# A change to a kernel

A Trainium2 kernel in raw Bass. Each change is traced through the code before it is run; then its result is given, and at the end why.

## The inputs

From the reference program:

~~~python
D_MODEL = 1024
BATCH = 1
SEQ = 128
DEPTH = 2
DEC_BATCH = 1
DEC_SEQ = 128
PAST_LEN = 128
GRID_W = 64
N_HEADS = 4
QK_NOPE = 128
QK_ROPE = 64
V_DIM = 128
Q_LORA = 384
KV_LORA = 256
POOL_W = 512
POOL_GROUPS = 4
POOL_WINDOWS = (2, 4, 8, 16)
POOL_CH = POOL_W // POOL_GROUPS
D_MIX = N_HEADS * V_DIM + POOL_W
D_IN = Q_LORA + KV_LORA + QK_ROPE + POOL_W
D_FF = 2816
N_EXPERTS = 8
TOP_K = 2
D_FF_EXPERT = 3584
N_DENSE = (DEPTH + 1) // 2
N_MOE = DEPTH // 2
ROPE_BASE = 10000.0
EPS = 1e-6
Q_BLOCK = 128
kernel_name = "hymba_mla_pool_prefix_dit_step"
_drawn_inputs = setup_inputs
def setup_inputs(seed: int = 0) -> dict:
    key = jax.random.key(seed)
    ks = iter(jax.random.split(key, 32))
    f32 = jnp.float32
    def nrm(shape, fan_in, mult=1.0):
        return jax.random.normal(next(ks), shape, f32) * (mult * fan_in ** -0.5)
    def gain(shape):
        return 1.0 + 0.02 * jax.random.normal(next(ks), shape, f32)
    return {
        "x_prompt": jax.random.normal(next(ks), (BATCH, SEQ, D_MODEL), f32),
        "x_sample": jax.random.normal(next(ks), (DEC_BATCH, DEC_SEQ, D_MODEL), f32),
        "c": jax.random.normal(next(ks), (DEC_BATCH, D_MODEL), f32),
        "cache_ckv": jax.random.normal(next(ks), (DEC_BATCH, DEPTH, PAST_LEN, KV_LORA), f32),
        "cache_kpe": jax.random.normal(next(ks), (DEC_BATCH, DEPTH, PAST_LEN, QK_ROPE), f32),
        "c_ctx": jax.random.normal(next(ks), (D_MODEL,), f32),
        "norm1_g": gain((DEPTH, D_MODEL)),
        "norm2_g": gain((DEPTH, D_MODEL)),
        "w_ada": nrm((DEPTH, D_MODEL, 6 * D_MODEL), D_MODEL, 0.5),
        "b_ada": 0.02 * jax.random.normal(next(ks), (DEPTH, 6 * D_MODEL), f32),
        "w_in": nrm((DEPTH, D_MODEL, D_IN), D_MODEL),
        "q_norm_g": gain((DEPTH, Q_LORA)),
        "kv_norm_g": gain((DEPTH, KV_LORA)),
        "w_uq": nrm((DEPTH, Q_LORA, N_HEADS * (QK_NOPE + QK_ROPE)), Q_LORA),
        "w_ukv": nrm((DEPTH, KV_LORA, N_HEADS * (QK_NOPE + V_DIM)), KV_LORA),
        "w_pool": nrm((DEPTH, POOL_GROUPS, POOL_CH, POOL_CH), POOL_CH),
        "pool_scale": gain((DEPTH, POOL_W)),
        "w_out": nrm((DEPTH, D_MIX, D_MODEL), D_MIX),
        "ffn_w_gate": nrm((N_DENSE, D_MODEL, D_FF), D_MODEL),
        "ffn_w_up": nrm((N_DENSE, D_MODEL, D_FF), D_MODEL),
        "ffn_w_down": nrm((N_DENSE, D_FF, D_MODEL), D_FF),
        "moe_w_router": nrm((N_MOE, D_MODEL, N_EXPERTS), D_MODEL),
        "moe_w_gate": nrm((N_MOE, N_EXPERTS, D_MODEL, D_FF_EXPERT), D_MODEL),
        "moe_w_up": nrm((N_MOE, N_EXPERTS, D_MODEL, D_FF_EXPERT), D_MODEL),
        "moe_w_down": nrm((N_MOE, N_EXPERTS, D_FF_EXPERT, D_MODEL), D_FF_EXPERT),
        "final_norm_g": gain((D_MODEL,)),
    }
def setup_inputs(seed=0):
    import zlib
    import numpy as np
    out = dict(_drawn_inputs(seed))
    spreads = {}
    factors = {'cache_kpe': 3.466,
     'norm1_g': 2.874,
     'norm2_g': 3.145,
     'q_norm_g': 7.433,
     'kv_norm_g': 2.89,
     'pool_scale': 5.742,
     'final_norm_g': 2.796}
    for name, (base, spread) in spreads.items():
        noise = np.random.default_rng([zlib.crc32(name.encode()), seed]).standard_normal(out[name].shape)
        drawn = base * np.exp(spread * noise) if base else spread * noise
        out[name] = __import__('jax').numpy.asarray(drawn.astype(out[name].dtype))
    for name, factor in factors.items():
        out[name] = (out[name] * factor).astype(out[name].dtype)
    return out
~~~

## The kernel

This version passes the check below. Parts that the changes do not touch are left out, as marked.

~~~python
import numpy as np
import concourse.bass as bass
from concourse import mybir
from contextlib import ExitStack
D = 1024
T = 128
DEPTH = 2
PAST = 128
GRID_W = 64
NH = 4
NOPE = 128
ROPE = 64
VD = 128
QL = 384
KL = 256
POOL_WINDOWS = (2, 4, 8, 16)
NG = len(POOL_WINDOWS)
POOL_W = 512
FF = 2816
# ... lines 20 to 23 left out
KD = D // 128
# ... lines 25 to 27 left out
ADA = 6 * D
ADA_COLS = 512
ADA_ITEMS = ADA // ADA_COLS
FC = 256
FSTEPS = FF // FC
EC = 512
ESTEPS = FE // EC
SLOTS = 7
SLOT = 2048
PIECE = 1024
PIECES = 7
# ... lines 39 to 43 left out
TP = T + 2 * PAD
C_ID, C_ROT, C_COS, C_SIN, C_TRI, C_IOTA, C_CNT = (128 * i for i in range(7))
C_SEL = C_CNT + NG * 128
C_COLS = C_SEL + 2
V_BADA, V_N1, V_N2 = 0, 96, 112
V_FIN, V_PS, V_QG, V_KG, V_CC, V_C = (128 + i for i in (0, 8, 16, 22, 26, 34))
V_B_ROWS = 42
def constants():
# ... lines 52 to 61 left out
    half = ROPE // 2
# ... lines 63 to 66 left out
    out[:, C_COS:C_COS + 128] = np.tile(np.cos(ang), (2, 1))
    out[:, C_SIN:C_SIN + 128] = np.tile(np.sin(ang), (2, 1))
    out[:, C_TRI:C_TRI + 128] = np.triu(np.ones((128, 128)), 1)
    out[:, C_IOTA:C_IOTA + 128] = np.arange(128)
# ... lines 71 to 95 stand in the diff
    return ADA_PLACES[place][0] if place in ADA_PLACES else ()
def stream():
    def ada(*place):
# ... lines 99 to 115 stand in the diff
ITEM = {x: n for n, x in enumerate(STREAM)}
N0 = len(STREAM)
MOE0 = -(-N0 // SLOTS) * SLOTS
PIECE0 = [2 * sum(x[0] not in DIRECT for x in STREAM[:n]) for n in range(N0 + 1)]
MP0 = PIECE0[N0]
def first(kind, l, j):
# ... lines 122 to 131 stand in the diff
for _n, _x in enumerate(STREAM):
    _count[_n % SLOTS] += 16 * TRANSFERS.get(_x[0], 1)
    ARRIVED.append(_count[_n % SLOTS])
# ... lines 135 to 148 left out
def program(nc, ins, consts, y_prompt, y_sample, new_ckv, new_kpe):
# ... lines 150 to 158 left out
    with ctx:
        place_at = [-(-nc.sbuf_base // 32) * 32]
        def sb(name, *shape, dt=f32):
            t = nc.alloc_sbuf_tensor_at(name, list(shape), dt, offset=place_at[0])
            place_at[0] += -(-4 * int(np.prod(shape[1:])) // 32) * 32
            return t
        def sem(name):
            return ctx.enter_context(nc.semaphore(name))
        ring = sb("ring", 128, SLOTS, SLOT)
        high = sb("high", 128, PIECES, PIECE, dt=f32r)
        low = sb("low", 128, PIECES, PIECE, dt=f32r)
        cst = sb("cst", 128, C_COLS)
        xT = sb("xT", 128, KD, N2)
# ... lines 172 to 185 stand in the diff
        oh = sb("oh", 128, 4, 2, NE)
        over = sb("over", 128, 1, dt=i32)
# ... lines 188 to 223 left out
        up = cut(NG, 2, TP)
# ... lines 225 to 241 left out
        ps = ctx.enter_context(nc.psum_tensor("ps", [128, 8, 512], f32))
        in_slot = [sem(f"in_slot{i}") for i in range(SLOTS)]
        high_ready, low_ready, pieces_used, direct_used = (sem(x) for x in ("high_ready", "low_ready", "pieces_used", "direct_used"))
        small_in, x_in, router_in = sem("small_in"), sem("x_in"), sem("router_in")
# ... lines 246 to 252 stand in the diff
        hxh_ready, hx_ready = sem("hxh_ready"), sem("hx_ready")
        cacheT_ready, kv_done = sem("cacheT_ready"), sem("kv_done")
        u_ready, sqqk_ready, ssqk_done, kpe_rot_done = (sem(x) for x in ("u_ready", "sqqk_ready", "ssqk_done", "kpe_rot_done"))
        msqk_ready, rtqk_ready, qkvn_ready, kpe_ready = (sem(x) for x in ("msqk_ready", "rtqk_ready", "qkvn_ready", "kpe_ready"))
        qraw_ready, qpe_rot_done, qpe_ready = (sem(x) for x in ("qraw_ready", "qpe_rot_done", "qpe_ready"))
        k_ready, v_ready, s_done, nmx_ready, p_ready, pn_ready = (sem(x) for x in ("k_ready", "v_ready", "s_done", "nmx_ready", "p_ready", "pn_ready"))
        pT_done, pT_low_ready, pT_high_ready, o_done, oh_ready, ol_ready = (sem(x) for x in ("pT_done", "pT_low_ready", "pT_high_ready", "o_done", "oh_ready", "ol_ready"))
        pool_ready, pooledh_ready, pooledl_ready = (sem(x) for x in ("pool_ready", "pooledh_ready", "pooledl_ready"))
        kv_outT_done, kv_out_ready, stored = (sem(x) for x in ("kv_outT_done", "kv_out_ready", "stored"))
        fsg_ready, fh_ready, fxh_ready, fx_ready = (sem(x) for x in ("fsg_ready", "fh_ready", "fxh_ready", "fx_ready"))
        h2T_done, h2_ready, logits_done, sel_ready, rank_done = (sem(x) for x in ("h2T_done", "h2_ready", "logits_done", "sel_ready", "rank_done"))
        e1_ready, top2_ready = sem("e1_ready"), sem("top2_ready")
        P_ready, Pg_ready, PgT_done, PgT_first_ready, PgT_last_ready = (sem(x) for x in ("P_ready", "Pg_ready", "PgT_done", "PgT_first_ready", "PgT_last_ready"))
        moe_zero, over_ready, shift_ready = sem("moe_zero"), sem("over_ready"), sem("shift_ready")
        esg_ready, eh_ready, ehT_done, ehTh_ready, ehT_ready = (sem(x) for x in ("esg_ready", "eh_ready", "ehT_done", "ehTh_ready", "ehT_ready"))
        Y_ready, cmb_done, acc_ready = sem("Y_ready"), sem("cmb_done"), sem("acc_ready")
        gat_done, xgh_ready, xg_ready = sem("gat_done"), sem("xgh_ready"), sem("xg_ready")
        outT_done, y_first_ready, y_second_ready = (sem(x) for x in ("outT_done", "y_first_ready", "y_second_ready"))
        dve_step, act_step, pool_step = sem("dve_step"), sem("act_step"), sem("pool_step")
        ident = cst[:, C_ID:C_ID + 128]
        class Steps:
            def __init__(self, eng, semaphore):
                self.eng, self.sem, self.n = eng, semaphore, 0
            def __call__(self, instruction):
                self.n += 1
                instruction.then_inc(self.sem, 1)
                self.eng.wait_ge(self.sem, self.n)
        def slot(n, k, width):
            return ring[:, n % SLOTS, 0:k * width].rearrange("p (k n) -> p k n", k=k)
# ... lines 282 to 285 left out
        def raw_piece(n, half):
            kind, _, j = STREAM[n]
# ... lines 288 to 294 left out
        def halves(q, like):
            for t in (high, low):
                a = t[:, q % PIECES, :]
                if len(like.shape) == 4:
                    yield a.rearrange("p (k o n) -> p k o n", k=KD, o=2)
                else:
# ... lines 301 to 312 stand in the diff
        block = ctx.enter_context(nc.Block())
        @block.sync
        def _(sp):
# ... lines 316 to 325 left out
            sp.dma_start(cst[:, :], consts).then_inc(small_in, 16)
# ... lines 327 to 329 left out
            for n, (kind, l, j) in enumerate(STREAM):
# ... lines 331 to 333 left out
                if kind == "cache":
                    sp.dma_start(ring[:, n % SLOTS, 0:KL], ins["cache_ckv"][0, l]).then_inc(s, 16)
                    for i in range(2):
                        sp.dma_start(ring[:, n % SLOTS, KL + i * ROPE:KL + (i + 1) * ROPE], ins["cache_kpe"][0, l]).then_inc(s, 16)
                elif kind == "pool":
                    sp.dma_start(slot(n, NG, 128), ins["w_pool"][l].rearrange("g c d -> c g d")).then_inc(s, 16)
                elif kind == "uq":
                    a, b = ((0, 2), (2, KQ))[j]
                    sp.dma_start(slot(n, b - a, NH * (NOPE + ROPE)), w["uq"][l][:, a:b, :]).then_inc(s, 16)
                elif kind == "ukv":
                    sp.dma_start(slot(n, KK, NH * (NOPE + VD)), w["ukv"][l]).then_inc(s, 16)
                elif kind == "ada":
                    b, half = divmod(j, 2)
# ... lines 347 to 353 left out
            def load(e, i):
                what, c, half = expert_item(i)
# ... lines 356 to 365 left out
            def rest(e, rnd):
                for i in range(SLOTS, E_ITEMS):
                    if i != SLOTS + 1:
                        sp.wait_ge(low_ready, (e + NE * rnd) * E_PIECES + (MP0 + 2 * (max(i, SLOTS + 1) - SLOTS + 1)))
# ... lines 370 to 394 left out
            sp.dma_start(y_prompt, yout[:, 0:D]).then_inc(stored, 16)
            sp.wait_ge(y_first_ready, 2)
            sp.wait_ge(y_second_ready, 2)
            sp.dma_start(y_sample, yout[:, D:2 * D]).then_inc(stored, 16)
            sp.wait_ge(stored, 16 * (2 + 2 * DEPTH))
# ... lines 400 to 405 stand in the diff
            wa = win[:, 0, :].rearrange("p (g b t) -> p g b t", g=NG, b=2)
            wb = win[:, 1, :].rearrange("p (g b t) -> p g b t", g=NG, b=2)
            for l in range(DEPTH):
# ... lines 409 to 432 left out
        def _(act):
# ... lines 434 to 439 left out
            def upto(q_end):
                for q in range(split[0], min(q_end, MP0)):
                    n = next(n for n in range(N0) if PIECE0[n + 1] > q)
                    half = q - PIECE0[n]
                    if half == 0:
                        act.wait_ge(in_slot[n % SLOTS], ARRIVED[n])
                    if q >= PIECES:
                        act.wait_ge(pieces_used, q - PIECES + 1)
                    raw = raw_piece(n, half)
                    A(next(halves(q, raw)), raw, ACT.Copy).then_inc(high_ready, 1)
# ... lines 450 to 458 stand in the diff
                    act.wait_ge(x_ready, 4 * t + r + 1)
                    A(sq[:, 2 * r:2 * r + 2, :], xT[:, 2 * r:2 * r + 2, :], ACT.Square).then_inc(sq_ready, 1)
# ... lines 461 to 465 left out
            def norm_b(t, halves_too=True):
                l, i = divmod(t, 2)
                act.wait_ge(normed, 2 * t + 1)
                act.wait_ge(amod_ready, t + 1)
                for k in range(KD // 2, KD):
                    for b in range(2):
                        x = hT[:, k, b * T:(b + 1) * T]
                        last = A(x, x, ACT.Identity, bias=mod[:, l, 24 * i + k, b:b + 1], scale=amod[:, l, i, k, b:b + 1])
                last.then_inc(h_last_ready, 1)
                for q in range(2 if halves_too else 0):
# ... lines 476 to 503 stand in the diff
                A(kpe_raw, ps[:, 2, N2:2 * N2], ACT.Copy)
# ... lines 505 to 517 stand in the diff
                A(qpe, ps[:, 3, :], ACT.Copy).then_inc(qraw_ready, 1)
                take_rows(blocks_at("latents", l)[-1])
                act.wait_ge(kv_done, 3 * l + 1)
# ... lines 521 to 527 stand in the diff
                        last = A(p[:, h, a:z], ps[:, 4 + h, a:z], ACT.Exp, bias=stat[:, 8 + 2 * h + b:9 + 2 * h + b],
                                 scale=SCALE, accum_out=stat[:, 16 + 2 * h + b:17 + 2 * h + b])
                last.then_inc(p_ready, 1)
                for m in blocks_at("softmax", l):
# ... lines 532 to 534 left out
                A(pT[:, 1, :], ps[:, 2, 0:3 * 128], ACT.Copy).then_inc(pT_low_ready, 1)
                act.wait_ge(direct_used, 4 * l + DIRECT_USED["pool", 0])
                for g in range(NG):
                    last = A(hx[:, NH + g, 0, :], ps[:, 6 + g // 2, (g % 2) * N2:(g % 2 + 1) * N2], ACT.Copy, scale=vecT[:, V_PS + NG * l + g:V_PS + NG * l + g + 1])
                last.then_inc(pooledh_ready, 1)
                act.wait_ge(o_done, l + 1)
# ... lines 541 to 577 stand in the diff
                    n, half = divmod(i, 2)
                    s = n % SLOTS
                    if half == 0:
                        act.wait_ge(in_slot[s], k * (16 * PER_EXPERT[s]) + (MOE_ARRIVED[s] + 16 * (n // SLOTS + 1)))
                    act.wait_ge(pieces_used, k * E_PIECES + (MP0 + i - PIECES + 1))
                    A(high[:, (MP0 + i) % PIECES, :], ring[:, s, half * PIECE:(half + 1) * PIECE], ACT.Copy).then_inc(high_ready, 1)
# ... lines 584 to 587 left out
            A(stat[:, 28:29], stat[:, 24:25], ACT.Silu).then_inc(esg_ready, 1)
# ... lines 589 to 592 left out
            A(h2[:, 1, 512:1024], ps[:, 3, :], ACT.Copy).then_inc(h2_ready, 1)
# ... lines 594 to 598 left out
            def take_Y():
                A(Y[:, 0:512], ps[:, 4, :], ACT.Copy)
                A(Y[:, 512:1024], ps[:, 5, :], ACT.Copy).then_inc(Y_ready, 1)
            def experts(rnd):
# ... lines 603 to 634 left out
                act.wait_ge(pieces_used, NE * (rnd + 1) * E_PIECES + MP0)
# ... lines 636 to 643 left out
            for b in range(2):
                A(yout[:, b * D:b * D + 512], ps[:, 1 + 2 * b, :], ACT.Copy).then_inc(y_first_ready, 1)
        @block.vector
        def _(dve):
# ... lines 648 to 650 left out
            AHEAD = PIECES - 1
            def upto(q_end):
                for q in range(split[0], min(q_end, MP0)):
                    n = next(n for n in range(N0) if PIECE0[n + 1] > q)
                    raw = raw_piece(n, q - PIECE0[n])
                    hi, lo = halves(q, raw)
                    dve.wait_ge(high_ready, q + 1)
                    V.tensor_tensor(lo, raw, hi, ALU.subtract).then_inc(low_ready, 1)
                    split[0] = q + 1
            dve.wait_ge(vecT_done, 1)
            V.tensor_copy(vecT[:, :], ps[:, 0, 0:128 + V_B_ROWS]).then_inc(vecT_ready, 1)
            dve.wait_ge(xT_done, 1)
            for q in range(2):
# ... lines 664 to 671 stand in the diff
                V.tensor_scalar(rs[:, :], ps[:, 0, 0:N2], 1.0 / D, EPS, ALU.mult, ALU.add).then_inc(ms_ready, 1)
                dve.wait_ge(rt_ready, t + 1)
                step(V.reciprocal(rs[:, :], rs[:, :]))
                if t == 2 * DEPTH:
                    for k in range(KD):
                        V.scalar_tensor_tensor(hT[:, k, :], xT[:, k, :], vecT[:, V_FIN + k:V_FIN + k + 1], rs[:, :], ALU.mult, ALU.mult).then_inc(h_ready, 1)
                else:
                    for q in (1, 0):
# ... lines 680 to 694 stand in the diff
                        x = slice(4 * q, 4 * q + 4)
                        V.tensor_tensor(hx[:, x, 1, :], hT[:, x, :], hx[:, x, 0, :], ALU.subtract).then_inc(hx_ready, 1)
            def take_mod(m):
                l, j = divmod(m, ADA_ITEMS)
                dve.wait_ge(modT_done, m + 1)
                bias = vecT[:, V_BADA + 48 * l + 4 * j:V_BADA + 48 * l + 4 * j + 4].rearrange("p (m o) -> p m o", o=1).to_broadcast([128, 4, 2])
                V.tensor_tensor(mod[:, l, 4 * j:4 * j + 4, :], mod_turned(m).rearrange("p (m c) -> p m c", c=2), bias, ALU.add).then_inc(mod_ready, 1)
            def take_amod(l, i):
                dve.wait_ge(mod_ready, l * ADA_ITEMS + 6 * i + 4)
                sc, vg = ((8, V_N1), (32, V_N2))[i]
                g = vecT[:, vg + KD * l:vg + KD * (l + 1)].rearrange("p (m o) -> p m o", o=1).to_broadcast([128, KD, 2])
                V.scalar_tensor_tensor(amod[:, l, i, :, :], mod[:, l, sc:sc + KD, :], 1.0, g, ALU.add, ALU.mult).then_inc(amod_ready, 1)
                dve.wait_ge(amod_ready, 2 * l + i + 1)
# ... lines 708 to 714 stand in the diff
            take_amod(0, 0)
            def residual(l, i, k, src):
# ... lines 717 to 721 left out
                if k == KD - 1:
# ... lines 723 to 742 stand in the diff
                    dve.wait_ge(pool_ready, l)
                for i in range(2):
                    last = V.tensor_copy(up[:, 2 * i:2 * i + 2, :, PAD:PAD + T], ps[:, 4 + i, :].rearrange("p (g b t) -> p g b t", g=2, b=2))
# ... lines 746 to 748 left out
                V.tensor_scalar(sqqk[:, 3, :], ps[:, 1, N2:2 * N2], 1.0 / KL, EPS, ALU.mult, ALU.add).then_inc(msqk_ready, 1)
# ... lines 750 to 756 left out
                for m in range(KQ):
                    V.scalar_tensor_tensor(cqT[:, m, :], cqT[:, m, :], vecT[:, V_QG + KQ * l + m:V_QG + KQ * l + m + 1], sqqk[:, 0, :], ALU.mult, ALU.mult)
                for m in range(KK):
# ... lines 760 to 766 stand in the diff
                q2 = qpe
# ... lines 768 to 771 left out
                for i, b in enumerate((0, 6, 7)):
                    if i < 2:
                        dve.wait_ge(kv_done, 3 * l + 2 + i)
                    else:
# ... lines 776 to 782 stand in the diff
                step(V.reduce_max(mx[:, :, 1], ps[:, 4:8, T:3 * T], AX.X))
# ... lines 784 to 787 left out
                V.tensor_tensor(p[:, :, 0:T], p[:, :, 0:T], ri[:, :, 0:1].to_broadcast([128, NH, T]), ALU.mult)
# ... lines 789 to 795 stand in the diff
                dve.wait_ge(pooledh_ready, l + 1)
                for g in range(NG):
                    last = V.scalar_tensor_tensor(hx[:, NH + g, 1, :], ps[:, 6 + g // 2, (g % 2) * N2:(g % 2 + 1) * N2],
                                                  vecT[:, V_PS + NG * l + g:V_PS + NG * l + g + 1], hx[:, NH + g, 0, :], ALU.mult, ALU.subtract)
                last.then_inc(pooledl_ready, 1)
                dve.wait_ge(oh_ready, l + 1)
                for i in range(2):
# ... lines 803 to 809 stand in the diff
                    dve.wait_ge(pieces_used, end("out", l, j))
                    for m in (2 * j, 2 * j + 1):
                        residual(l, 0, m, lambda k, b: ps[:, k // 2, (k % 2) * N2 + b * T:(k % 2) * N2 + (b + 1) * T])
                for m in blocks_at("out", l)[-1:]:
                    take_mod(m)
# ... lines 815 to 840 stand in the diff
                residual(0, 1, k, lambda k, b: ps[:, 2 + k // 2, (k % 2) * N2 + b * T:(k % 2) * N2 + (b + 1) * T])
            mixer(1)
            def split_e(k, a, z):
                for i in range(a, z):
                    n, half = divmod(i, 2)
                    q = (MP0 + i) % PIECES
                    dve.wait_ge(high_ready, k * E_PIECES + (MP0 + i + 1))
                    V.tensor_tensor(low[:, q, :], ring[:, n % SLOTS, half * PIECE:(half + 1) * PIECE], high[:, q, :], ALU.subtract).then_inc(low_ready, 1)
# ... lines 849 to 967 left out
        def _(pe):
            mm = nc.tensor.matmul
            def arrived(kind, l, j):
                n = ITEM[kind, l, j]
                pe.wait_ge(in_slot[n % SLOTS], ARRIVED[n])
                return n
            def piece(q, k):
                pe.wait_ge(low_ready, q + 1)
                return tuple(t[:, q % PIECES, :].rearrange("p (k n) -> p k n", k=k) for t in (high, low))
# ... lines 977 to 986 left out
            def norm(t):
                if t == 0:
                    pe.wait_ge(vecT_ready, 1)
                for k in range(KD):
                    if k % 2 == 0:
# ... lines 992 to 1014 stand in the diff
                    if m == 1:
                        norm(0)
                    mod_rows(m)
                    if m != blocks[0]:
                        turn_mod(m - 1)
            modulation(blocks_at("start", 0))
            turn_mod(blocks_at("start", 0)[-1])
            def project(out, q, x, waits=None):
                hi, lo = piece(q, KD)
# ... lines 1024 to 1030 left out
                last.then_inc(pieces_used, 1)
            def half_bank(bank, half):
                return ps[:, bank, half * N2:(half + 1) * N2]
            def direct(out, ws, x):
                for k, w in enumerate(ws):
                    last = mm(out, w, x[:, k, :], start=k == 0, stop=k == len(ws) - 1)
                return last
# ... lines 1038 to 1044 stand in the diff
                cache = slot(arrived("cache", l, 0), 3, 128)
# ... lines 1046 to 1060 stand in the diff
                for m in range(KK):
                    last = mm(ps[:, 1, N2:2 * N2], ones[:, :], sqqk[:, KQ + m, :], start=m == 0, stop=m == KK - 1)
                last.then_inc(ssqk_done, 1)
                rot = cst[:, C_ROT:C_ROT + 128]
                mm(ps[:, 2, 0:T], rot, kpe_raw[:, T:], start=True, stop=True).then_inc(kpe_rot_done, 1)
                pe.wait_ge(mod_ready, blocks_at("latents", l)[0])
# ... lines 1067 to 1084 left out
                mm(ps[:, 2, 0:N2], rot, q2[:, :, T:], start=True, stop=True).then_inc(qpe_rot_done, 1)
# ... lines 1086 to 1091 left out
                pe.wait_ge(mod_ready, blocks_at("latents", l)[-1] + 1)
# ... lines 1093 to 1099 left out
                for h in range(NH):
                    pp = slice(64 * (h % 2), 64 * (h % 2) + 64)
                    for b, (a, z) in enumerate(((0, T), (T, 3 * T))):
                        mm(ps[:, 4 + h, a:z], qT[:, h, b * T:(b + 1) * T], kT[:, h, a:z], start=True, stop=False)
# ... lines 1104 to 1110 stand in the diff
                for g in range(NG):
# ... lines 1112 to 1118 stand in the diff
                last.then_inc(pT_done, 1)
# ... lines 1120 to 1129 left out
                pe.wait_ge(ol_ready, l + 1)
                for m in range(KD):
# ... lines 1132 to 1147 stand in the diff
                pe.wait_ge(fx_ready, c + 1)
                for k in range(FC // 128):
                    hi, lo = piece(first("down", 0, c) + k, 1)
# ... lines 1151 to 1158 left out
                    last.then_inc(pieces_used, 1)
            for c in range(FSTEPS):
                for w, kind in enumerate(("gate", "up")):
                    if c:
# ... lines 1163 to 1177 stand in the diff
            pe.wait_ge(h_last_ready, 4)
            pe.wait_ge(router_in, 16)
            pe.wait_ge(kv_out_ready, 2)
# ... lines 1181 to 1209 left out
            def experts(rnd):
# ... lines 1211 to 1223 left out
                with pe.Fori(0, NE) as e:
# ... lines 1225 to 1228 left out
                    def into_hidden(bank, i):
                        for q in range(4):
                            hi, lo = piece_e(i + q, 2)
# ... lines 1232 to 1244 left out
                    def down(c):
                        pe.wait_ge(ehT_ready, k * ESTEPS + (c + 2))
                        for r in range(EC // 128):
                            hi, lo = piece_e(piece_d(c) + r, 1)
# ... lines 1249 to 1312 left out
~~~

## The check

Each version is built for the chip and then run in the instruction-level simulator with its race detector on. The run must end, and the outputs must be finite and agree with the reference within bounds. A version can fail by a data race, a semaphore race, a deadlock, NaN or inf, wrong values, a read of memory that it has not written, or a refusal by the build. The simulator fills memory that was never written with NaN and refuses most reads of bytes that still belong to an earlier tile.

## Change 1, to the kernel above

~~~diff
--- before.py
+++ after.py
@@ -71,25 +71,19 @@
     for g, w in enumerate(POOL_WINDOWS):
         cnt = np.minimum(t + w // 2, T) - np.maximum(t - w // 2, 0)
         out[:, C_CNT + g * 128:C_CNT + (g + 1) * 128] = (1.0 / cnt).astype(np.float32)
-    out[0:4, C_SEL:C_SEL + 2] = np.tile(np.eye(2), (2, 1))
+    for j in range(4):
+        out[32 * j:32 * j + 2, C_SEL:C_SEL + 2] = np.eye(2)
     return out
-DIRECT = ("cache", "uq", "ukv", "pool")
+DIRECT = ("cache", "uq", "ukv", "pool", "ada")
 IN_COLS = ((0, 256), (256, 512), (512, QL + KL + ROPE), (704, 960), (960, 1216))
 ADA_PLACES = {
     ("start", 0): ((0, 1, 2, 3), (6, 7), 5),
     ("latents", 0): ((4, 5, 6), (6, 7), 0),
     ("softmax", 0): ((7,), (0, 1), 2),
     ("out", 0): ((8, 9), (6, 7), 5),
-    ("norm2", 0): ((10, 11), (6, 7), 5),
-    ("ffn", 1): ((12,), (6, 6), 7),
-    ("ffn", 3): ((13,), (6, 6), 7),
-    ("ffn", 5): ((14,), (6, 6), 7),
-    ("norm1", 1): ((15, 16), (6, 1), 7),
-    ("latents", 1): ((17, 18), (6, 7), 0),
-    ("softmax", 1): ((19,), (0, 1), 2),
-    ("out", 1): ((20, 21), (6, 7), 5),
-    ("norm2", 1): ((22, 23), (6, 7), 5),
+    ("latents", 1): ((21, 22, 23), (6, 7), 0),
 }
+ADA_PLACES |= {("ffn", c): ((10 + c,), (6, 6), 7) for c in range(FSTEPS)}
 ADA_PLACE = {m: place for place, (blocks, _, _) in ADA_PLACES.items() for m in blocks}
 assert sorted(ADA_PLACE) == list(range(DEPTH * ADA_ITEMS))
 def blocks_at(*place):
@@ -99,17 +93,16 @@
         return [("ada",) + divmod(2 * m + i, 2 * ADA_ITEMS) for m in blocks_at(*place) for i in range(2)]
     out = ada("start", 0)
     for l in range(DEPTH):
-        out += [("cache", l, 0)] + ada("norm1", l) + [("in", l, j) for j in range(5)]
+        out += [("cache", l, 0)] + [("in", l, j) for j in range(5)]
         latents = ada("latents", l)
         out += latents[:-2] + [("uq", l, 0), ("uq", l, 1)] + latents[-2:] + [("ukv", l, 0)]
         out += ada("softmax", l) + [("pool", l, 0)]
-        out += [("out", l, 0), ("out", l, 1)] + ada("out", l) + [("out", l, 2), ("out", l, 3)] + ada("norm2", l)
+        out += [("out", l, 0), ("out", l, 1)] + ada("out", l) + [("out", l, 2), ("out", l, 3)]
         if l == 0:
             for c in range(FSTEPS):
-                out += [("gate", l, c), ("up", l, c)]
+                out += [("gate", l, c)] + ada("ffn", c) + [("up", l, c)]
                 if c:
                     out += [("down", l, c - 1)]
-                out += ada("ffn", c)
             out += [("down", l, FSTEPS - 1)]
     return out
 STREAM = stream()
@@ -122,10 +115,11 @@
     return PIECE0[ITEM[kind, l, j]]
 def end(kind, l, j):
     return PIECE0[ITEM[kind, l, j] + 1]
-def ada_first(m):
-    return first("ada", *divmod(2 * m, 2 * ADA_ITEMS))
-def ada_end(m):
-    return ada_first(m) + 4
+def within(kind, l, j):
+    return PIECE0[min(ITEM[kind, l, j] + SLOTS + 1, N0)]
+def ada_items(m):
+    l, j = divmod(2 * m, 2 * ADA_ITEMS)
+    return (l, j), (l, j + 1)
 TRANSFERS = {"cache": 3}
 _count = [0] * SLOTS
 ARRIVED = []
@@ -172,14 +166,13 @@
         sq = sb("sq", 128, KD, N2)
         ones = sb("ones", 128, 128)
         vecT = sb("vecT", 128, 128 + V_B_ROWS)
-        silu_f = sb("silu_f", 128, KD, 2)
-        silu_c = sb("silu_c", 128, KD, 4, dt=f32r)
+        silu_c = sb("silu_c", 128, KD, 32)
         mod = sb("mod", 128, DEPTH, 48, 2)
         amod = sb("amod", 128, DEPTH, 2, KD, 2)
-        mrow = sb("mrow", 4, 2, ADA_COLS)
+        mrow = sb("mrow", 128, 2, ADA_COLS)
         rs = sb("rs", 128, N2)
         wr = sb("wr", 128, KD, NE)
-        kv_out = sb("kv_out", 128, DEPTH, KL + ROPE)
+        kv_out = sb("kv_out", 128, KL + ROPE)
         stat = sb("stat", 128, 64)
         rt8 = sb("rt8", 128, 2, 8)
         rti = sb("rti", 128, 2, 8, dt=u32)
@@ -246,7 +239,7 @@
         ones_set, pads_set = sem("ones_set"), sem("pads_set")
         vecT_done, vecT_ready = sem("vecT_done"), sem("vecT_ready")
         xT_done, x_ready = sem("xT_done"), sem("x_ready")
-        silu_ready, siluh_ready, silul_ready = sem("silu_ready"), sem("siluh_ready"), sem("silul_ready")
+        silu_zero, silu_ready, ada_used = sem("silu_zero"), sem("silu_ready"), sem("ada_used")
         mrow_ready, modT_done, mod_ready, amod_ready = (sem(x) for x in ("mrow_ready", "modT_done", "mod_ready", "amod_ready"))
         sq_ready, ss_done, ms_ready, rt_ready = (sem(x) for x in ("sq_ready", "ss_done", "ms_ready", "rt_ready"))
         normed, h_ready, h_last_ready = sem("normed"), sem("h_ready"), sem("h_last_ready")
@@ -301,12 +294,14 @@
                     yield a.rearrange("p (k n) -> p k n", k=like.shape[1])
         def free(eng, n):
             kind, l, j = STREAM[n]
-            if kind in DIRECT:
+            if kind == "ada":
+                eng.wait_ge(ada_used, 2 * ADA_ITEMS * l + j + 1)
+            elif kind in DIRECT:
                 eng.wait_ge(direct_used, 4 * l + DIRECT_USED[kind, j])
             else:
                 eng.wait_ge(low_ready, PIECE0[n + 1])
         def mod_rows_of(m):
-            return ps[0:4, ADA_PLACES[ADA_PLACE[m]][1][m % 2], :]
+            return ps[:, ADA_PLACES[ADA_PLACE[m]][1][m % 2], :]
         def mod_turned(m):
             return ps[:, ADA_PLACES[ADA_PLACE[m]][2], 0:8]
         TURNED_BANKS = (4, 5, 2, 3)
@@ -400,6 +395,7 @@
         @block.gpsimd
         def _(pool):
             step = Steps(pool, pool_step)
+            nc.gpsimd.memset(silu_c[:, :, :], 0.0).then_inc(silu_zero, 1)
             nc.gpsimd.memset(ones[:, :], 1.0).then_inc(ones_set, 1)
             pool.wait_ge(xT_done, 1)
             nc.gpsimd.memset(up, 0.0).then_inc(pads_set, 1)
@@ -450,9 +446,8 @@
                     split[0] = q + 1
             AHEAD = PIECES - 1
             act.wait_ge(vecT_ready, 1)
-            A(silu_f[:, :, :].rearrange("p k c -> p c k"), vecT[:, V_CC:V_CC + 2 * KD].rearrange("p (c k) -> p c k", c=2), ACT.Silu).then_inc(silu_ready, 1)
-            act.wait_ge(silu_ready, 1)
-            A(silu_c[:, :, 0:2], silu_f[:, :, :], ACT.Copy).then_inc(siluh_ready, 1)
+            act.wait_ge(silu_zero, 1)
+            A(silu_c[:, :, 0:2].rearrange("p k c -> p c k"), vecT[:, V_CC:V_CC + 2 * KD].rearrange("p (c k) -> p c k", c=2), ACT.Silu).then_inc(silu_ready, 1)
             squared = [0]
             def squares(t, pairs):
                 for r in pairs:
@@ -476,28 +471,22 @@
                     act.wait_ge((h_ready, h_last_ready)[q], t + 1)
                     A(hx[:, 4 * q:4 * q + 4, 0, :], hT[:, 4 * q:4 * q + 4, :], ACT.Copy).then_inc(hxh_ready, 1)
             def take_rows(m):
-                act.wait_ge(pieces_used, ada_end(m))
+                act.wait_ge(ada_used, 2 * m + 2)
                 if m >= 2:
                     act.wait_ge(modT_done, m - 1)
                 A(mrow[:, m % 2, :], mod_rows_of(m), ACT.Copy).then_inc(mrow_ready, 1)
             for m in blocks_at("start", 0):
                 if m == 2:
                     norm_a(0)
-                upto(ada_end(m) + 2)
                 if m == 0:
                     squares(0, range(4))
                 take_rows(m)
             def mixer(l):
                 if l:
-                    upto(PIECE0[ITEM["cache", l, 0]] + AHEAD)
+                    upto(min(PIECE0[ITEM["cache", l, 0]] + AHEAD, within("down", 0, FSTEPS - 1)))
                     norm_a(2 * l)
-                    take_rows(blocks_at("norm1", l)[0])
-                    upto(ada_end(blocks_at("norm1", l)[1]))
-                    norm_b(2 * l)
-                    take_rows(blocks_at("norm1", l)[1])
-                else:
-                    norm_b(2 * l)
-                upto(end("in", l, 2) + AHEAD)
+                norm_b(2 * l)
+                upto(end("in", l, 4))
                 act.wait_ge(pieces_used, end("in", l, 2))
                 A(cqT[:, 0:2, :], ps[:, 1, :], ACT.Copy)
                 A(cqT[:, 2, :], ps[:, 2, 0:N2], ACT.Copy)
@@ -505,13 +494,11 @@
                 step(A(rqk, ps[:, 3, :], ACT.Copy))
                 A(sqqk[:, 0:KQ, :], cqT, ACT.Square)
                 A(sqqk[:, KQ:, :], rqk, ACT.Square).then_inc(sqqk_ready, 1)
-                upto(end("in", l, 4) + AHEAD)
+                upto(min(end("in", l, 4) + AHEAD, within("in", l, 4)))
                 act.wait_ge(msqk_ready, l + 1)
                 A(sqqk[:, 0:2, :], sqqk[:, 2:4, :], ACT.Sqrt).then_inc(rtqk_ready, 1)
                 for m in blocks_at("latents", l)[:-1]:
-                    upto(ada_end(m))
                     take_rows(m)
-                upto(ada_end(blocks_at("latents", l)[-1]))
                 act.wait_ge(direct_used, 4 * l + DIRECT_USED["uq", 0])
                 A(qT[:, 0:2, :], ps[:, 4, :], ACT.Copy)
                 A(qT[:, 2:4, :], ps[:, 5, :], ACT.Copy)
@@ -521,7 +508,7 @@
                 for h, b in enumerate((4, 5, 3, 1)):
                     last = A(kT[:, h, :], ps[:, b, 0:3 * 128], ACT.Copy)
                 last.then_inc(k_ready, 1)
-                upto(PIECE0[ITEM["ukv", l, 0]] + PIECES)
+                upto(min(PIECE0[ITEM["ukv", l, 0]] + PIECES, within("ukv", l, 0)))
                 act.wait_ge(nmx_ready, l + 1)
                 for h in range(NH):
                     for b, (a, z) in enumerate(((0, T), (T, 3 * T))):
@@ -541,37 +528,34 @@
                 A(hx[:, 0:2, 0, :], ps[:, 4, :].rearrange("p (h t) -> p h t", h=2), ACT.Copy)
                 A(hx[:, 2:4, 0, :], ps[:, 5, :].rearrange("p (h t) -> p h t", h=2), ACT.Copy).then_inc(oh_ready, 1)
                 for m in blocks_at("out", l):
-                    upto(ada_end(m) + AHEAD)
                     take_rows(m)
                 for j in range(4):
-                    upto(end("out", l, j) + AHEAD)
+                    upto(min(end("out", l, j) + AHEAD, within("out", l, j)))
                     squares(2 * l + 1, (j,))
                 act.wait_ge(kv_outT_done, l + 1)
-                A(kv_out[:, l, :], ps[:, 4, 0:KL + ROPE], ACT.Copy).then_inc(kv_out_ready, 1)
+                if l:
+                    act.wait_ge(stored, 32)
+                A(kv_out[:, :], ps[:, 4, 0:KL + ROPE], ACT.Copy).then_inc(kv_out_ready, 1)
                 act.wait_ge(kv_out_ready, l + 1)
-                act.dma_start(new_ckv[0, l], kv_out[:, l, 0:KL]).then_inc(stored, 16)
-                act.dma_start(new_kpe[0, l], kv_out[:, l, KL:KL + ROPE]).then_inc(stored, 16)
+                act.dma_start(new_ckv[0, l], kv_out[:, 0:KL]).then_inc(stored, 16)
+                act.dma_start(new_kpe[0, l], kv_out[:, KL:KL + ROPE]).then_inc(stored, 16)
                 upto(end("out", l, 3) + PIECES)
                 norm_a(2 * l + 1)
-                upto(ada_end(blocks_at("norm2", l)[-1]))
                 norm_b(2 * l + 1, l == 0)
-                for m in blocks_at("norm2", l):
-                    take_rows(m)
             mixer(0)
             for c in range(FSTEPS):
-                upto(end("gate", 0, c) + AHEAD)
+                upto(min(end("gate", 0, c) + AHEAD, within("gate", 0, c)))
                 act.wait_ge(pieces_used, end("gate", 0, c))
                 if c >= 2:
                     act.wait_ge(fh_ready, c - 1)
                 A(fsg[:, c % 2, :], ps[:, 0, :], ACT.Silu).then_inc(fsg_ready, 1)
-                upto(end("up", 0, c) + AHEAD)
+                for m in blocks_at("ffn", c):
+                    take_rows(m)
+                upto(min(end("up", 0, c) + AHEAD, within("up", 0, c)))
                 act.wait_ge(fh_ready, c + 1)
                 if c >= 2:
                     act.wait_ge(pieces_used, end("down", 0, c - 2))
                 A(fx[:, c % 2, :, 0, :], fh[:, c % 2, :].rearrange("p (k t) -> p k t", t=N2), ACT.Copy).then_inc(fxh_ready, 1)
-                for m in blocks_at("ffn", c):
-                    upto(ada_end(m) + AHEAD)
-                    take_rows(m)
             mixer(1)
             def split_e(k, a, z):
                 for i in range(a, z):
@@ -664,8 +648,6 @@
                 for b in range(2):
                     last = V.tensor_copy(xT[:, 4 * q:4 * q + 4, b * T:(b + 1) * T], ps[:, 1 + 2 * b + q, :].rearrange("p (k t) -> p k t", k=4))
             last.then_inc(x_ready, 4)
-            dve.wait_ge(siluh_ready, 1)
-            V.tensor_tensor(silu_c[:, :, 2:4], silu_f[:, :, :], silu_c[:, :, 0:2], ALU.subtract).then_inc(silul_ready, 1)
             dve.wait_ge(vecT_ready, 1)
             def norm_a(t):
                 dve.wait_ge(ss_done, t + 1)
@@ -680,15 +662,13 @@
                         x = slice(4 * q, 4 * q + 4)
                         V.tensor_tensor(hT[:, x, :], xT[:, x, :], rs[:, :].rearrange("p (o t) -> p o t", o=1).to_broadcast([128, 4, N2]), ALU.mult).then_inc(normed, 1)
                     dve.wait_ge(normed, 2 * t + 2)
-            def norm_b(t, blocks, halves_too=True):
+            def norm_b(t, halves_too=True):
                 l, i = divmod(t, 2)
                 for k in range(KD // 2):
                     for b in range(2):
                         x = hT[:, k, b * T:(b + 1) * T]
                         last = V.tensor_scalar(x, x, amod[:, l, i, k, b:b + 1], mod[:, l, 24 * i + k, b:b + 1], ALU.mult, ALU.add)
                 last.then_inc(h_ready, 1)
-                if blocks:
-                    upto(ada_end(blocks[-1]))
                 if halves_too:
                     for q in range(2):
                         dve.wait_ge(hxh_ready, 2 * t + q + 1)
@@ -708,7 +688,6 @@
             for m in blocks_at("start", 0):
                 if m == 2:
                     norm_a(0)
-                upto(ada_end(m) + 2)
                 if m:
                     take_mod(m - 1)
             take_mod(blocks_at("start", 0)[-1])
@@ -723,20 +702,16 @@
                     dve.wait_ge(x_ready, 4 * (2 * l + i + 2))
             def mixer(l):
                 if l:
-                    upto(PIECE0[ITEM["cache", l, 0]] + AHEAD)
+                    upto(min(PIECE0[ITEM["cache", l, 0]] + AHEAD, within("down", 0, FSTEPS - 1)))
+                    take_amod(l, 0)
                     norm_a(2 * l)
-                    take_mod(blocks_at("norm1", l)[0])
-                    take_amod(l, 0)
-                norm_b(2 * l, blocks_at("norm1", l))
+                norm_b(2 * l)
                 dve.wait_ge(direct_used, 4 * l + DIRECT_USED["cache", 0])
                 if l:
                     dve.wait_ge(pieces_used, end("down", 0, FSTEPS - 1))
                 V.tensor_copy(ckvT[:, :, 2 * T:], ps[:, 3, 0:2 * PAST].rearrange("p (k t) -> p k t", k=KK))
                 V.tensor_copy(kpeT[:, 2 * T:], ps[:, 3, 2 * PAST:3 * PAST]).then_inc(cacheT_ready, 1)
-                if l:
-                    upto(end("in", l, 0) + 3)
-                    take_mod(blocks_at("norm1", l)[1])
-                upto(end("in", l, 4) + AHEAD)
+                upto(min(end("in", l, 4) + AHEAD, within("in", l, 4)))
                 dve.wait_ge(pieces_used, end("in", l, 4))
                 dve.wait_ge(pads_set, 1)
                 if l:
@@ -760,7 +735,6 @@
                     last = V.scalar_tensor_tensor(ckvT[:, m, 0:N2], rqk[:, m, :], vecT[:, V_KG + KK * l + m:V_KG + KK * l + m + 1], sqqk[:, 1, :], ALU.mult, ALU.mult)
                 last.then_inc(qkvn_ready, 1)
                 for m in blocks_at("latents", l)[:-1]:
-                    upto(ada_end(m + 1))
                     take_mod(m)
                 dve.wait_ge(qpe_rot_done, l + 1)
                 cos, sin = (cst[:, a:a + T].rearrange("p (o t) -> p o t", o=1).to_broadcast([128, 2, T]) for a in (C_COS, C_SIN))
@@ -776,7 +750,7 @@
                         dve.wait_ge(direct_used, 4 * l + DIRECT_USED["ukv", 0])
                     last = V.tensor_copy(v[:, i, :], ps[:, b, :])
                 last.then_inc(v_ready, 1)
-                upto(PIECE0[ITEM["ukv", l, 0]] + 4)
+                upto(min(PIECE0[ITEM["ukv", l, 0]] + 4, within("ukv", l, 0)))
                 dve.wait_ge(s_done, l + 1)
                 mx = stat[:, 0:8].rearrange("p (h b) -> p h b", b=2)
                 V.reduce_max(mx[:, :, 0], ps[:, 4:8, 0:T], AX.X)
@@ -789,7 +763,7 @@
                 V.tensor_tensor(p[:, :, T:], p[:, :, T:], ri[:, :, 1:2].to_broadcast([128, NH, 2 * T]), ALU.mult).then_inc(pn_ready, 1)
                 for m in blocks_at("softmax", l):
                     take_mod(m)
-                upto(PIECE0[ITEM["ukv", l, 0]] + PIECES)
+                upto(min(PIECE0[ITEM["ukv", l, 0]] + PIECES, within("ukv", l, 0)))
                 dve.wait_ge(pT_done, l + 1)
                 V.tensor_copy(pT[:, 2, :], ps[:, 3, 0:3 * 128])
                 V.tensor_copy(pT[:, 3, :], ps[:, 0, 0:3 * 128]).then_inc(pT_high_ready, 1)
@@ -803,7 +777,7 @@
                     last = V.tensor_tensor(hx[:, 2 * i:2 * i + 2, 1, :], ps[:, 4 + i, :].rearrange("p (h t) -> p h t", h=2), hx[:, 2 * i:2 * i + 2, 0, :], ALU.subtract)
                 last.then_inc(ol_ready, 1)
                 for j in range(4):
-                    upto(end("out", l, j) + AHEAD)
+                    upto(min(end("out", l, j) + AHEAD, within("out", l, j)))
                     if j == 2:
                         for m in blocks_at("out", l)[:-1]:
                             take_mod(m)
@@ -815,26 +789,22 @@
                 take_amod(l, 1)
                 upto(end("out", l, 3) + PIECES)
                 norm_a(2 * l + 1)
-                norm_b(2 * l + 1, blocks_at("norm2", l), l == 0)
+                norm_b(2 * l + 1, l == 0)
                 if l == 0:
                     upto(end("gate", 0, 0))
-                for m in blocks_at("norm2", l):
-                    take_mod(m)
             mixer(0)
             for c in range(FSTEPS):
-                upto(end("up", 0, c) + AHEAD)
+                upto(min(end("up", 0, c) + AHEAD, within("up", 0, c)))
                 dve.wait_ge(pieces_used, end("up", 0, c))
                 dve.wait_ge(fsg_ready, c + 1)
                 V.tensor_tensor(fh[:, c % 2, :], fsg[:, c % 2, :], ps[:, 1, :], ALU.mult).then_inc(fh_ready, 1)
                 dve.wait_ge(fxh_ready, c + 1)
                 dve.wait_ge(fh_ready, c + 1)
                 V.tensor_tensor(fx[:, c % 2, :, 1, :], fh[:, c % 2, :].rearrange("p (k t) -> p k t", t=N2), fx[:, c % 2, :, 0, :], ALU.subtract).then_inc(fx_ready, 1)
+                for m in blocks_at("ffn", c):
+                    take_mod(m)
                 if c:
-                    upto(end("down", 0, c - 1) + AHEAD)
-                    for m in blocks_at("ffn", c - 1):
-                        take_mod(m)
-                for m in blocks_at("ffn", c):
-                    upto(ada_end(m) + AHEAD)
+                    upto(min(end("down", 0, c - 1) + AHEAD, within("down", 0, c - 1)))
             upto(end("down", 0, FSTEPS - 1) + AHEAD)
             dve.wait_ge(pieces_used, end("down", 0, FSTEPS - 1))
             for k in range(KD):
@@ -992,23 +962,22 @@
                         pe.wait_ge(sq_ready, 4 * t + k // 2 + 1)
                     last = mm(ps[:, 0, 0:N2], ones[:, :], sq[:, k, :], start=k == 0, stop=k == KD - 1)
                 last.then_inc(ss_done, 1)
-            pe.wait_ge(silul_ready, 1)
+            pe.wait_ge(silu_ready, 1)
             def mod_rows(m):
                 if m >= 2:
                     pe.wait_ge(mrow_ready, m if len(set(ADA_PLACES[ADA_PLACE[m]][1])) == 1 else m - 1)
-                for q in range(4):
-                    hi, lo = piece(ada_first(m) + q, 2)
-                    for i in range(2):
-                        for w in (hi, lo):
-                            k = 2 * q + i
-                            last = mm(mod_rows_of(m), silu_c[:, k, :], w[:, i, :], start=q == 0 and i == 0 and w is hi, stop=q == 3 and i == 1 and w is lo)
-                    last.then_inc(pieces_used, 1)
+                for half, (l, j) in enumerate(ada_items(m)):
+                    w = slot(arrived("ada", l, j), KD // 2, ADA_COLS)
+                    for i in range(4):
+                        k = 4 * half + i
+                        last = mm(mod_rows_of(m)[32 * i:32 * i + 32, :], silu_c[:, k, :], w[:, i, :], start=half == 0, stop=half == 1)
+                    last.then_inc(ada_used, 1)
             def turn_mod(m):
                 pe.wait_ge(mrow_ready, m + 1)
                 if m:
                     pe.wait_ge(mod_ready, m)
                 for q in range(4):
-                    last = mm(mod_turned(m)[:, 2 * q:2 * q + 2], mrow[:, m % 2, q * 128:(q + 1) * 128], cst[0:4, C_SEL:C_SEL + 2], start=True, stop=True)
+                    last = mm(mod_turned(m)[:, 2 * q:2 * q + 2], mrow[:, m % 2, q * 128:(q + 1) * 128], cst[:, C_SEL:C_SEL + 2], start=True, stop=True)
                 last.then_inc(modT_done, 1)
             def modulation(blocks):
                 for m in blocks:
@@ -1038,7 +1007,6 @@
             def mixer(l):
                 if l:
                     norm(2 * l)
-                    mod_rows(blocks_at("norm1", l)[0])
                     pe.wait_ge(x_ready, 4 * (2 * l + 1))
                 else:
                     pe.wait_ge(x_ready, 4)
@@ -1046,15 +1014,10 @@
                 for m in range(3):
                     last = nc.tensor.transpose(ps[:, 3, m * 128:(m + 1) * 128], cache[:, m, :], ident)
                 last.then_inc(direct_used, 1)
-                if l:
-                    turn_mod(blocks_at("norm1", l)[0])
-                    mod_rows(blocks_at("norm1", l)[1])
                 for i, (bank, half) in enumerate(((1, 0), (1, 1), (2, 0), (3, 0), (3, 1), (2, 1), (4, 0), (4, 1), (5, 0), (5, 1))):
                     if i == 3:
                         pe.wait_ge(cacheT_ready, l + 1)
                     project(half_bank(bank, half), first("in", l, 0) + i, None, (4 * l + 1) if i == 0 else None)
-                    if l and i == 1:
-                        turn_mod(blocks_at("norm1", l)[1])
                 pe.wait_ge(sqqk_ready, l + 1)
                 for m in range(KQ):
                     mm(ps[:, 1, 0:N2], ones[:, :], sqqk[:, m, :], start=m == 0, stop=m == KQ - 1)
@@ -1104,7 +1067,8 @@
                         last = mm(ps[:, 4 + h, a:z], q2[pp, h // 2, b * T:(b + 1) * T], kpeT[pp, a:z], start=False, stop=True)
                 last.then_inc(s_done, 1)
                 modulation(blocks_at("softmax", l))
-                turn_mod(blocks_at("softmax", l)[-1])
+                for m in blocks_at("softmax", l)[-1:]:
+                    turn_mod(m)
                 pe.wait_ge(p_ready, l + 1)
                 pe.wait_ge(pool_ready, l + 1)
                 wp = slot(arrived("pool", l, 0), NG, 128)
@@ -1112,7 +1076,8 @@
                     last = mm(half_bank(6 + g // 2, g % 2), wp[:, g, :], poolT[:, g, :], start=True, stop=True)
                 last.then_inc(direct_used, 1)
                 pe.wait_ge(pn_ready, l + 1)
-                pe.wait_ge(mod_ready, blocks_at("softmax", l)[-1] + 1)
+                for m in blocks_at("softmax", l)[-1:]:
+                    pe.wait_ge(mod_ready, m + 1)
                 for h, b in enumerate((1, 2, 3, 0)):
                     for i in range(3):
                         last = nc.tensor.transpose(ps[:, b, i * 128:(i + 1) * 128], p[:, h, i * 128:(i + 1) * 128], ident)
@@ -1132,16 +1097,12 @@
                     if m == 4:
                         modulation(blocks_at("out", l))
                     project(half_bank(m // 2, m % 2), first("out", l, m // 2) + m % 2, None)
-                turn_mod(blocks_at("out", l)[-1])
+                for m in blocks_at("out", l)[-1:]:
+                    turn_mod(m)
                 for m in range(KK):
                     nc.tensor.transpose(ps[:, 4, m * 128:(m + 1) * 128], ckvT[:, m, 0:T], ident)
                 nc.tensor.transpose(ps[:, 4, KL:KL + ROPE], kpe_raw[0:ROPE, 0:T], ident[0:ROPE, 0:ROPE]).then_inc(kv_outT_done, 1)
                 norm(2 * l + 1)
-                mod_rows(blocks_at("norm2", l)[0])
-                mod_rows(blocks_at("norm2", l)[1])
-                turn_mod(blocks_at("norm2", l)[0])
-                if l:
-                    turn_mod(blocks_at("norm2", l)[-1])
             mixer(0)
             pe.wait_ge(kv_out_ready, 1)
             def ffn_down(c):
@@ -1163,15 +1124,14 @@
                         pe.wait_ge((fsg_ready, fh_ready)[w], c)
                     for m in range(2):
                         project(half_bank(w, m), first(kind, 0, c) + m, None, 3 if c == 0 and w == 0 and m == 0 else None)
-                    if c == 0 and w == 0:
-                        turn_mod(blocks_at("norm2", 0)[-1])
+                    if w == 0:
+                        modulation(blocks_at("ffn", c))
+                for m in blocks_at("ffn", c):
+                    turn_mod(m)
                 if c == 1:
-                    pe.wait_ge(mod_ready, blocks_at("norm2", 0)[-1] + 1)
+                    pe.wait_ge(mod_ready, blocks_at("out", 0)[-1] + 1)
                 if c:
                     ffn_down(c - 1)
-                    for m in blocks_at("ffn", c - 1):
-                        turn_mod(m)
-                modulation(blocks_at("ffn", c))
             ffn_down(FSTEPS - 1)
             mixer(1)
             pe.wait_ge(h_ready, 4)
~~~

### Trace

1. The hunks, in order.
 - `constants`: the selector has ones at rows 32j, 32j+1 instead of rows 0..3.
 - `DIRECT` gains `"ada"`. `ADA_PLACES`: blocks 10..20 move to `ffn` 0..10 (rows bank 6, turned bank 7), and 21..23 move to `latents` 1. norm1, norm2, softmax 1 and out 1 are empty.
 - `stream`: the ada items move. `within` and `ada_items` are new.
 - Buffers: `silu_c` is [128,8,32] f32, `mrow` has 128 rows, `kv_out` is single, `silu_f` is gone.
 - Semaphores: `silu_zero` and `ada_used` are in; `siluh_ready` and `silul_ready` are out.
 - `free` and `mod_rows_of` change (all 128 partitions). Pool gets a memset of `silu_c`.
 - ACT and DVE: `upto` bounds are capped, the split of ada is gone, `take_rows` waits on `ada_used`, and `stored` is waited for.
 - PE: `mod_rows` does four column tiles, `turn_mod` contracts over 128, and the ffn, norm1, softmax, out and norm2 places are rearranged.

2. Stream positions by hand. ada 0..7; cache 8; in 9..13; ada blocks 4,5 at 14..17; uq 18,19; block 6 at 20,21; ukv 22; block 7 at 23,24; pool 25; out 26,27; blocks 8,9 at 28..31; out 32,33; gate0 34; block 10 at 35,36; up0 37; gate1 38; 39,40; up1 41; down0 42. Each later c adds five items: gate10 83, 84,85, up10 86, down9 87, down10 88. Then cache 89; in 90..94; blocks 21,22 at 95..98; uq 99,100; block 23 at 101,102; ukv 103; pool 104; out 105..108. So N0=109 and MP0=102. Blocks 0..3, 4..6, 7, 8..9, 10..20 and 21..23 cover all 24, so the assert holds.

3. The arithmetic of the rows. `silu_c[:, k, :]` gives M=32, and the output is partitions 32i..32i+31 of one bank, 512 fp32. Is a start in each quadrant of one bank harmful? The Trainium skill (PSUM) says the zero region is the bank times the quadrants written, so half 0 starts each of four quadrants and half 1 (`start=False`) accumulates in its own. It also allows column tiles at 32j. The k values are 0..3 then 4..7, in a slot of 4×512=2048, the same order as the old two-k pieces. Closed.

4. Are all rows of `mrow` defined? Columns 2..31 of `silu_c` are zeroed by Pool. ACT waits `silu_zero` 1 before the Silu, and PE waits `silu_ready`. All four quadrants are written before the second `ada_used` increment; `take_rows` waits 2m+2. `turn_mod` then sums rows 32j+c against the selector. That the other selector rows are zero rests on the left-out initialisation of `out`; the old form had ones only in rows 0..3 and shows no other write there. The sum over j is the full K sum.

5. Is modulation ready where used? `take_amod(0,1)` waits 10: blocks 0..9 are done by out 0. The layer 0 FFN gate is blocks 10,11, taken at c=0,1. DVE waits `pieces_used` of down10, and PE had waited `mod_ready` 20 in `turn_mod(20)`, which orders them. `take_amod(1,0)` waits 16 and `take_amod(1,1)` waits 22, with blocks 21..23 in latents 1. The gates 16,17 are earlier. Closed.

6. Bank reuse. Block 10 goes to bank 6 after `mrow_ready` 10. The turn goes to bank 7, last read as row 9, and `turn_mod(10)` waits `mrow_ready` 11. Block 11 in bank 6 waits `mrow_ready` 11. gate and up use banks 0,1 and down uses 2..5. Bank 5 held the turned block 9; c=1 waits `mod_ready` 10. Block 21 takes bank 7, where block 20 was turned: PE waits `mod_ready` `blocks_at("latents", 1)[0]` = 21 before it. Block 22 in bank 6 waits `mrow_ready` 21. In softmax 1 the removed `mod_ready` wait guarded only the turned bank; `p_ready` and `pn_ready` still order the reads of banks 0..3. The left-out PE latents lines serve three blocks at l=0 already and are written in terms of `l`.

7. The start: could ACT, DVE and PE block? PE: rows 0, `norm(0)` (needs `squares`, done by ACT at m=0), rows 1, turn 0. ACT takes row 1, then `norm_a(0)` waits for DVE, which reaches it after `take_mod(0)`. No cycle.

8. Do the `upto` calls ask for an item that an unused ada slot holds back? `in` l=0: the bound is min(16, PIECE0[21]=10)=10. At ukv: min(17, PIECE0[30]=14)=14, needing item 27 and so item 20 freed; row 6 has already been taken. At out j=0: min(18,18). Items 32,33 need 25 and 26 freed; SP loads in order, so 30,31 need 23,24 (block 7), used in softmax. ACT takes rows 8 and 9 first; PE reaches them with pieces 10..13, already split, and `mod_rows(9)` needs only `mrow_ready` 8. j=3: 24, item 38, needing 31 used.

9. The uncapped `upto(end("out", 0, 3) + PIECES)` is 25. Piece 24 is item 41, slot of item 34, whose split (20 pieces) is done; `pieces_used` 18 is met. Closed.

10. FFN. c=0: ACT splits to 26 (piece 25 needs `pieces_used` 19, the first gate piece), takes row 10, then splits to 28 (item 42 needs 35, ada half 0, used). DVE to 28, fh, fx, `take_mod(10)`. c=1: ACT to 30 (item 43 needs 36), row 11, to 32. PE `turn_mod(11)` needs `mod_ready` 11, given at c=0. DVE then wants 34, which ACT supplies at c=2 going to 36; that needs `pieces_used` 29, after down0 (fx 1) and gate2 (fsg 2), both available. c=10: ACT to 84, then 86 (item 90 needs 83). DVE afterwards wants 90: items 91,92 need 84,85, which PE used. ACT gives 90 at the start of mixer 1 before `norm_a`; piece 89 needs `pieces_used` 83, inside `ffn_down(10)`. No cycle.

11. Mixer 1. ACT to 94 after `norm_b`; q=93 needs `pieces_used` 87, the third projection, before the `cacheT_ready` wait. DVE makes cacheT before its own `upto`. At ukv the bound is 101: item 108 needs 101, used before. Out: 102. Empty tuples go through `[-1:]` and loops harmlessly. The last seven items now include direct ones (102..104). The expert loads' waits are left out, but the split of piece 101 needs `pieces_used` 95, which PE reaches only after pool 104.

12. `kv_out` single: ACT waits `stored` 32 before overwriting. Only the two layer 0 stores can have counted by then (the y stores come at the end), so 32 means both landed. Closed.

13. Space: `silu_c` and `silu_f` go from 192 to 1024 bytes, `kv_out` drops 1280, `mrow` is unchanged per partition. A net shrink.

14. Weighing: no fault was found. The riskiest new access is the write of four quadrants of bank 6 during the FFN together with the ring slots that it holds; `mrow_ready` m, `ada_used` 2m+2 and the `within` caps close it. What remains is the left-out latents and expert-load code. The forecast is a pass.

Verdict before the run: it passes the check (chance of passing: 82 in 100).

### Result

The version passed the check. It also gave the right result on a Trainium2 chip.

## Why change 1 passed

A near version deadlocked:

~~~text
DeadlockException: Deadlock detected!
simulate(): machine quiescent with 53 timeline(s) still parked — deadlock:
  core 0 I-1112: parked on SemWait { wait: SyncWait { sync_type: semaphore, id: 138, ant_name: Some("u_ready"), wait_mode: sem_ge_imm, wait_value: Some(2), wait_reg: None }, receive_overhead_ns: 35 }
  core 0 I-1214: parked on SemWait { wait: SyncWait { sync_type: semaphore, id: 105, ant_name: Some("in_slot5"), wait_mode: sem_ge_imm, wait_value: Some(64), wait_reg: None }, receive_overhead_ns: 4 }
[cut]
~~~

From that version to this one:

~~~diff
--- before.py
+++ after.py
@@ -484,8 +484,8 @@
             def mixer(l):
                 if l:
-                    upto(PIECE0[ITEM["cache", l, 0]] + AHEAD)
+                    upto(min(PIECE0[ITEM["cache", l, 0]] + AHEAD, within("down", 0, FSTEPS - 1)))
                     norm_a(2 * l)
                 norm_b(2 * l)
-                upto(end("in", l, 2) + AHEAD)
+                upto(end("in", l, 4))
                 act.wait_ge(pieces_used, end("in", l, 2))
                 A(cqT[:, 0:2, :], ps[:, 1, :], ACT.Copy)
@@ -703,5 +703,5 @@
             def mixer(l):
                 if l:
-                    upto(PIECE0[ITEM["cache", l, 0]] + AHEAD)
+                    upto(min(PIECE0[ITEM["cache", l, 0]] + AHEAD, within("down", 0, FSTEPS - 1)))
                     take_amod(l, 0)
                     norm_a(2 * l)
~~~

The easiest place to break was ACT's split before `A(cqT[:, 0:2, :], ps[:, 1, :], ACT.Copy)`. The near version has `upto(end("in", l, 2) + AHEAD)` there. In layer 0 that is 6 + 6 = 12.

With `"ada"` in `DIRECT`, pieces 10 and 11 belong to item 26, `("out", 0, 0)`. Its slot is 26 % 7 = 5. Slot 5 receives items 5, 12, 19 and 26, so the wait is `in_slot5` >= 64, exactly the parked wait. Item 26 reuses the slot of item 19, `("uq", 0, 1)`, which PE frees only after the normalised latents. Those need ACT's copies and squares, which stand after the split. The cycle is closed. The parked `u_ready` wait is likely a consequence; its code is left out.

This version has `upto(end("in", l, 4))`, 10 pieces, ending with item 13. The later split is capped at `PIECE0[21]` = 10. Layer 1 had the same fault: 90 + 6 = 96 reaches item 105, which needs item 98 (that cycle: not run). Now it stops at 94.

In the kernel before the change, ada items held pieces, so 12 pieces past the start of `in` reached only the first latents item, whose slot came from a start block. The rule comes from the code; the message confirms the wait.

The trace in hindsight. Step 11 decided for layer 1: ACT to 94 with `pieces_used` 87 at the third projection. For layer 0, step 8 used only the later capped call, min(16, 10) = 10, and did not evaluate the earlier `upto(end("in", l, 4))`, the line whose near form hung; its value is also 10. The trace gives the ring reasoning but not this nearest risk. Steps 4, 6 and 11 rested partly on left-out lines: the initialisation of `out` in `constants`, PE's latents code and the expert loads. The pass settles these for the simulated run, and the chip run gave the right result.

To carry over. When items leave the counted piece stream but keep ring slots, recompute for each look-ahead which item it reaches. Check that the earlier item in that slot can be freed without anything the waiting engine does later.
